# A change to a kernel

A Trainium2 kernel in Tile. Each change is traced through the code before it is run; then its result is given, and at the end why.

## The inputs

From the reference program:

~~~python
D_MODEL = 1024
BATCH = 1
SEQ = 1024
DEPTH = 2
HEAD_DIM = 64
A_HEADS = 6
A_NOPE = 64
A_ROPE = 32
A_V = 64
Q_LORA = 768
KV_LORA = 256
ROPE_THETA = 10000.0
B_HEADS = 6
DILATED_PATTERNS = ((128, 1), (512, 4), (2048, 16))
C_HEADS = 4
IDX_HEADS = 8
IDX_DIM = 64
TOPK_MAX = 256
Q_BLOCK = 128
A_WIDTH = A_HEADS * A_V
B_WIDTH = B_HEADS * HEAD_DIM
C_WIDTH = C_HEADS * HEAD_DIM
MIX_WIDTH = A_WIDTH + B_WIDTH + C_WIDTH
N_ALIBI = B_HEADS + C_HEADS
SPLIT_SIZES = (Q_LORA, KV_LORA, A_ROPE,
               B_WIDTH, B_WIDTH, B_WIDTH,
               C_WIDTH, C_WIDTH, C_WIDTH,
               IDX_HEADS * IDX_DIM, IDX_DIM, IDX_HEADS,
               MIX_WIDTH)
IN_WIDTH = sum(SPLIT_SIZES)
SPLIT_POINTS = [int(v) for v in np.cumsum(SPLIT_SIZES)[:-1]]
ALPHA = (2 * DEPTH) ** 0.25
BETA = (8 * DEPTH) ** -0.25
kernel_name = "hybrid_mla_dilated_dsa_deepnorm"
F32 = jnp.float32
_drawn_inputs = setup_inputs
def setup_inputs(seed: int = 0) -> dict:
    key = jax.random.key(seed)
    ks = jax.random.split(key, 14)
    nrm = jax.random.normal
    return {
        "x": nrm(ks[0], (BATCH, SEQ, D_MODEL), F32),
        "c": nrm(ks[1], (BATCH, D_MODEL), F32),
        "w_ada": nrm(ks[2], (DEPTH, D_MODEL, 3 * D_MODEL), F32) * (0.1 * D_MODEL ** -0.5),
        "b_ada": nrm(ks[3], (DEPTH, 3 * D_MODEL), F32) * 0.02,
        "w_in": nrm(ks[4], (DEPTH, D_MODEL, IN_WIDTH), F32) * D_MODEL ** -0.5,
        "q_norm_g": 1.0 + 0.02 * nrm(ks[5], (DEPTH, Q_LORA), F32),
        "kv_norm_g": 1.0 + 0.02 * nrm(ks[6], (DEPTH, KV_LORA), F32),
        "w_uq": nrm(ks[7], (DEPTH, Q_LORA, A_HEADS * (A_NOPE + A_ROPE)), F32) * Q_LORA ** -0.5,
        "w_uk": nrm(ks[8], (DEPTH, KV_LORA, A_HEADS * A_NOPE), F32) * KV_LORA ** -0.5,
        "w_uv": nrm(ks[9], (DEPTH, KV_LORA, A_HEADS * A_V), F32) * KV_LORA ** -0.5,
        "w_out": nrm(ks[10], (DEPTH, MIX_WIDTH, D_MODEL), F32) * (BETA * MIX_WIDTH ** -0.5),
        "ln_g": 1.0 + 0.02 * nrm(ks[11], (DEPTH, D_MODEL), F32),
        "ln_b": 0.02 * nrm(ks[12], (DEPTH, D_MODEL), F32),
    }
def setup_inputs(seed=0):
    import zlib
    import numpy as np
    out = dict(_drawn_inputs(seed))
    spreads = {}
    factors = {'b_ada': 6.647, 'q_norm_g': 8.0, 'kv_norm_g': 8.0, 'w_uq': 2.985, 'w_uk': 3.328}
    for name, (base, spread) in spreads.items():
        noise = np.random.default_rng([zlib.crc32(name.encode()), seed]).standard_normal(out[name].shape)
        drawn = base * np.exp(spread * noise) if base else spread * noise
        out[name] = __import__('jax').numpy.asarray(drawn.astype(out[name].dtype))
    for name, factor in factors.items():
        out[name] = (out[name] * factor).astype(out[name].dtype)
    return out
~~~

## The kernel

This version passes the check below.

~~~python
import numpy as np
from contextlib import ExitStack
import concourse.bass as bass
import concourse.tile as tile
from concourse import mybir
from concourse._compat import with_exitstack
F32 = mybir.dt.float32
F32R = mybir.dt.float32r
BF16 = mybir.dt.bfloat16
I32 = mybir.dt.int32
AF = mybir.ActivationFunctionType
OP = mybir.AluOpType
AX = mybir.AxisListType
PSUM = bass.MemoryType.PSUM
DRAM = bass.MemoryType.DRAM
DEPTH = 2
D = 1024
S = 1024
P = 128
NB = 8
ALPHA = float((2 * DEPTH) ** 0.25)
NEG = -1.0e30
LOW = -3.0e38
IDX_LEN = [(qb + 1) * P for qb in range(2, NB)]
IDX_OFF = [sum(IDX_LEN[:i]) for i in range(len(IDX_LEN))]
IDX_TOT = sum(IDX_LEN)
NSEL = len(IDX_LEN)
SEL_ACT = (1, 2, 5)
SLOPES = [2.0 ** (-8.0 * (i + 1) / 10.0) for i in range(10)]
DEBUG = None
def pieces(n):
    if n <= 512:
        return [(0, n)]
    w = -(-n // 256) * P
    return [(0, w), (w, n - w)]
class Ring:
    def __init__(self, tiles):
        self.tiles, self.n = list(tiles), 0
    def next(self):
        t = self.tiles[self.n % len(self.tiles)]
        self.n += 1
        return t
@with_exitstack
def trunk(ctx: ExitStack, tc: tile.TileContext, a, out):
    nc = tc.nc
    pe, act, dve, pool, sp = nc.tensor, nc.scalar, nc.vector, nc.gpsimd, nc.sync
    sb = ctx.enter_context(tc.tile_pool(name="sb", bufs=1))
    small = ctx.enter_context(tc.tile_pool(name="small", bufs=3))
    ps_p = ctx.enter_context(tc.tile_pool(name="ps_p", bufs=2, space=PSUM))
    ps_s = ctx.enter_context(tc.tile_pool(name="ps_s", bufs=3, space=PSUM))
    ps_t = ctx.enter_context(tc.tile_pool(name="ps_t", bufs=2, space=PSUM))
    ps_o = ctx.enter_context(tc.tile_pool(name="ps_o", bufs=1, space=PSUM))
    dr = ctx.enter_context(tc.tile_pool(name="dr", bufs=1, space=DRAM))
    def tap(name, ap):
        if DEBUG is not None:
            DEBUG(nc, sp, name, ap)
    def mark(label):
        if DEBUG is not None:
            DEBUG.mark(nc, label)
    H = [sb.tile([P, 1024], F32R, name=f"h{i}") for i in range(16)]
    QK = Ring(sb.tile([P, 1024], F32R, name=f"qk{i}") for i in range(8))
    W = Ring(sb.tile([P, 1024], F32R, name=f"w{i}") for i in range(4))
    V = sb.tile([P, 6 * 1024], F32R, name="v")
    PT = Ring(sb.tile([P, 2, 512], F32R, name=f"pt{i}") for i in range(2))
    WR = Ring(sb.tile([P, 1024], F32, name=f"wr{i}") for i in range(2))
    PR = Ring(sb.tile([P, 512], F32, name=f"pr{i}") for i in range(6))
    BI = Ring(sb.tile([P, 1024], F32, name=f"bi{i}") for i in range(2))
    G = Ring(sb.tile([P, 1024], F32, name=f"g{i}") for i in range(2))
    RW = Ring(sb.tile([P, 512], F32, name=f"rw{i}") for i in range(2))
    acc = sb.tile([P, IDX_TOT], F32, name="acc")
    AC = [acc[:, IDX_TOT - (i + 1) * 1024:IDX_TOT - i * 1024] for i in range(4)]
    scr = sb.tile([P, 1024], mybir.dt.uint8, name="scr")
    scr8 = sb.tile([P, 1024], mybir.dt.uint8, name="scr8")
    o_ps = ps_o.tile([P, 2, 256], F32, name="O")
    ident = sb.tile([P, P], F32, name="ident")
    identb = sb.tile([P, P], BF16, name="identb")
    causb = sb.tile([P, P], BF16, name="causb")
    causf = sb.tile([P, P], F32, name="causf")
    ones = sb.tile([P, 1], F32, name="ones")
    sp.dma_start(ident, a["ident"])
    sp.dma_start(causf, a["causf"])
    dve.tensor_copy(identb, ident)
    dve.tensor_scalar(causb, causf, 0.0, NEG, OP.is_lt, OP.mult)
    dve.memset(ones, 1.0)
    mhalf = sb.tile([P, 1], F32, name="mhalf")
    dve.memset(mhalf, -0.5)
    wi = sb.tile([P, NB, 8], F32, name="wi")
    cs = sb.tile([P, 8], F32, name="cs")
    ccol = sb.tile([P, 8], F32, name="ccol")
    shift = sb.tile([P, 8], F32, name="shift")
    scale1 = sb.tile([P, 8], F32, name="scale1")
    gq = sb.tile([P, 6], F32, name="gq")
    gkv = sb.tile([P, 2], F32, name="gkv")
    scq = sb.tile([P, NB], F32, name="scq")
    cnt = sb.tile([P, NSEL], F32, name="cnt")
    cnt0 = sb.tile([P, NSEL], F32, name="cnt0")
    pas = sb.tile([P, NSEL], F32, name="pas")
    tv = sb.tile([P, NSEL], F32, name="tv")
    Xn = sb.tile([P, NSEL], I32, name="Xn")
    K1 = sb.tile([P, NSEL], I32, name="K1")
    K2 = sb.tile([P, NSEL], I32, name="K2")
    for b in range(NSEL):
        dve.memset(tv[:, b:b + 1], 255.5 if b not in SEL_ACT else 511.5 - IDX_LEN[b])
    Kb = sb.tile([P, NSEL], I32, name="Kb")
    Xb = sb.tile([P, NSEL], I32, name="Xb")
    mb = sb.tile([P, NSEL], I32, name="mb")
    thr = sb.tile([P, NSEL], I32, name="thr")
    y_d = [dr.tile([P, 1024], F32, name=f"y_d{i}") for i in range(8)]
    ga_d = [dr.tile([P, 1024], F32, name=f"ga_d{i}") for i in range(3)]
    cq_d = [dr.tile([P, 1024], F32, name=f"cq_d{i}") for i in range(8)]
    kr_d = dr.tile([32, 1024], F32, name="kr_d")
    g1_d = [dr.tile([1, 1024], F32, name=f"g1_d{i}") for i in range(DEPTH)]
    x1_d = [dr.tile([P, 1024], F32, name=f"x1_d{i}") for i in range(NB)]
    def bc(t):
        return t.bitcast(F32)
    def split_w(src, n, ring=None, lo_eng=None, raw=None):
        raw = raw if raw is not None else WR.next()
        hi, lo = (ring or W).next(), (ring or W).next()
        sp.dma_start(raw[:, :n], src)
        act.activation(hi[:, :n], raw[:, :n], AF.Copy)
        (lo_eng or pool).tensor_tensor(lo[:, :n], raw[:, :n], bc(hi[:, :n]), OP.subtract)
        return hi, lo
    def chain(ps, items):
        for i, (l, r) in enumerate(items):
            pe.matmul(ps, lhsT=l, rhs=r, start=(i == 0), stop=(i == len(items) - 1))
    def three(wh, wl, ah, al):
        return [(wh, ah), (wh, al), (wl, ah)]
    def project(wh, wl, nk, acts, evac):
        for half in range(2):
            cols = slice(half * 512, half * 512 + 512)
            ps = ps_p.tile([P, 512], F32, name="pj")
            items = []
            for k in range(nk):
                ws = slice(k * P, (k + 1) * P)
                items += three(wh[:, ws], wl[:, ws], acts[k][0][:, cols], acts[k][1][:, cols])
            chain(ps, items)
            evac(half, cols, ps)
    HA = [(H[2 * k], H[2 * k + 1]) for k in range(8)]
    def w_chunk(l, i):
        return split_w(a["wt"][l, i], 1024)
    def evac_q(Q, ps, cols, odd):
        r0, r1 = (64, 0) if odd else (0, 64)
        act.activation(Q[r0:r0 + 64, cols], ps[r0:r0 + 64], AF.Copy)
        dve.tensor_tensor(Q[r1:r1 + 64, cols], ps[r0:r0 + 64], bc(Q[r0:r0 + 64, cols]), OP.subtract)
    def evac_k(Kh, Kl, ps, cols):
        act.activation(Kh[64:128, cols], ps[64:128], AF.Copy)
        dve.tensor_tensor(Kl[64:128, cols], ps[64:128], bc(Kh[64:128, cols]), OP.subtract)
    def dup_k(Kh, Kl):
        pool.dma_start(Kh[0:64, :], Kh[64:128, :])
        pool.dma_start(Kl[0:64, :], Kl[64:128, :])
    def silu_gate(dst, ps):
        act.activation(dst, ps, AF.Tanh, scale=0.5)
        dve.scalar_tensor_tensor(dst, dst, 1.0, ps, OP.add, OP.mult)
    sp.dma_start(ccol, a["c"])
    act.activation(cs, ccol, AF.Tanh, scale=0.5)
    dve.scalar_tensor_tensor(cs, cs, 1.0, ccol, OP.add, OP.mult)
    dve.tensor_scalar(cs, cs, 0.5, None, OP.mult)
    def ada(l, t, wr, accum):
        mark("ada")
        dve.memset(accum, 0.0)
        sp.dma_start(accum[0:1, :], a["b_ada"][l, t])
        for k in range(8):
            w = wr.next()
            sp.dma_start(w, a["w_ada"][l, t, k])
            dve.scalar_tensor_tensor(accum, w, cs[:, k:k + 1], accum, OP.mult, OP.add)
    def part_sums(dst, src):
        for n in range(2):
            ps = ps_t.tile([P, 4, P], F32, name="T")
            for j in range(4):
                pe.transpose(ps[:, j, :], src[:, (4 * n + j) * P:(4 * n + j + 1) * P], ident)
            dve.tensor_reduce(dst[:, 4 * n:4 * n + 4], ps, AX.X, OP.add)
    def ada_row(l, accum):
        for n in range(2):
            ps = ps_t.tile([P, 512], F32, name="T")
            pe.matmul(ps[0:1, :], lhsT=ones, rhs=accum[:, n * 512:(n + 1) * 512], start=True, stop=True)
            act.activation(accum[0:1, n * 512:(n + 1) * 512], ps[0:1, :], AF.Identity, bias=1.0)
        sp.dma_start(g1_d[l], accum[0:1, :])
    def softmax(qb, banks, bias, scale):
        n = (qb + 1) * P
        mx = small.tile([P, 2], F32, name="mx")
        den = small.tile([P, 2], F32, name="den")
        out = []
        for i, (o, w) in enumerate(pieces(n)):
            p = PR.next()
            if bias is not None:
                c = (NB - 1 - qb) * P + o
                dve.tensor_tensor_reduce(p[:, :w], banks[i][:, :w], bias[:, c:c + w], 1.0,
                                         mx[:, 0:1] if i else LOW, OP.add, OP.max, accum_out=mx[:, i:i + 1])
            else:
                dve.tensor_scalar(p[:, :w], banks[i][:, :w], 1.0, None, OP.mult, OP.max, accum_out=mx[:, i:i + 1])
            out.append((p, o, w))
        m = mx[:, len(out) - 1:len(out)]
        if bias is not None:
            sc = scale
            dve.tensor_scalar(m, m, -scale, None, OP.mult)
        else:
            sc = scale[:, qb:qb + 1]
            if len(out) > 1:
                dve.tensor_tensor(m, m, mx[:, 0:1], OP.max)
            dve.tensor_scalar(m, m, sc, -1.0, OP.mult, OP.mult)
        for i, (p, o, w) in enumerate(out):
            act.activation(p[:, :w], p[:, :w], AF.Exp, bias=m, scale=sc, accum_out=den[:, i:i + 1])
        d = den[:, 0:1]
        if len(out) > 1:
            dve.tensor_tensor(d, d, den[:, 1:2], OP.add)
        dve.reciprocal(d, d)
        for p, o, w in out:
            pool.tensor_scalar(p[:, :w], p[:, :w], d, 0.5, OP.mult, OP.mult)
        def block(kb):
            p, o, w = out[0] if kb * P < out[0][2] else out[1]
            return p[:, kb * P - o:kb * P - o + P]
        return block
    def attend(lab, passes, vt, mask, bias, scale, y, r0):
        for g in range(NB // 2):
            p = []
            mark(f"S{lab}.{g}")
            for qb in (2 * g, 2 * g + 1):
                n = (qb + 1) * P
                banks = []
                for o, w in pieces(n):
                    ps = ps_s.tile([P, 512], F32, name="S")
                    ms = mask(qb, o, w, n)
                    tot = len(passes) + len(ms)
                    for i, (q, k) in enumerate(passes):
                        pe.matmul(ps[:, :w], lhsT=q[:, qb * P:(qb + 1) * P], rhs=k[:, o:o + w],
                                  start=(i == 0), stop=(i == tot - 1))
                    for i, (m, mo, mw) in enumerate(ms):
                        pe.matmul(ps[:, mo:mo + mw], lhsT=identb, rhs=m, start=False, stop=(i == len(ms) - 1))
                    banks.append(ps)
                p.append(softmax(qb, banks, bias, scale))
            o = o_ps[:, g % 2, :]
            mark(f"PV{lab}.{g}")
            for kp in range(g + 1):
                t = ps_t.tile([P, 512], F32, name="T")
                full = kp < g
                at = [(0, 0, 0), (0, 1, 128), (1, 1, 256)] if not full else \
                     [(0, 0, 0), (0, 1, 128), (1, 0, 256), (1, 1, 384)]
                for kk, j, c in at:
                    pe.transpose(t[:, c:c + P], p[j](2 * kp + kk), ident)
                n = len(at) * P
                pt = PT.next()
                act.activation(pt[:, 0, :n], t[:, :n], AF.Copy)
                dve.tensor_tensor(pt[:, 1, :n], t[:, :n], bc(pt[:, 0, :n]), OP.subtract)
                for kk in range(2):
                    kb = 2 * kp + kk
                    if kk == 1 and not full:
                        oc, pc = slice(128, 256), slice(256, 384)
                    else:
                        oc, pc = slice(0, 256), slice(kk * 256, kk * 256 + 256)
                    for e in range(2):
                        pe.matmul(o[:, oc], lhsT=vt(kb), rhs=pt[:, e, pc], start=(kb == 0 and e == 0),
                                  stop=(kb == 2 * g + 1 and e == 1), skip_group_check=True)
            s = small.tile([P, 256], F32, name="osum", bufs=2)
            lo = s[64 - r0:128 - r0]
            act.activation(lo, o[64:128, :], AF.Copy)
            dve.tensor_tensor(s[r0:r0 + 64], o[0:64, :], lo, OP.add)
            yc = y[r0:r0 + 64, g * 256:(g + 1) * 256]
            pool.tensor_tensor(yc, yc, s[r0:r0 + 64], OP.mult)
    def causal(qb, o, w, n):
        return [(causb, w - P, P)] if o + w == n else []
    KK, QI, BQK, CQK, GA, GB, GC, CKV, CQ = 0, 1, 5, 11, 15, 18, 21, 23, 25
    def natural(tb, wk, n0, n, k0=0):
        ps = ps_p.tile([P, 512], F32, name="pj")
        tok = slice(tb * P, (tb + 1) * P)
        items = []
        for k, (wh, wl) in enumerate(wk):
            ah, al = HA[k0 + k]
            items += [(ah[:, tok], wh), (al[:, tok], wh), (ah[:, tok], wl)]
        chain(ps[:, :n], items)
        return ps
    def evac_v(ps, tb, heads, to):
        Vv = V.rearrange("p (h t c) -> p t h c", h=6, t=NB)
        dst = Vv[:, tb, to:to + heads, :]
        src = ps[:, :heads * 64].rearrange("p (h c) -> p h c", h=heads)
        act.activation(dst[:, :, 0:64], src, AF.Copy)
        dve.tensor_tensor(dst[:, :, 64:128], src, bc(dst[:, :, 0:64]), OP.subtract)
    def vblk(h):
        return lambda kb: V[:, h * 1024 + kb * P:h * 1024 + (kb + 1) * P]
    def mod_h(src, half, k, f):
        cols = slice(half * 512, half * 512 + 512)
        dve.tensor_scalar(f, src, scale1[:, k:k + 1], shift[:, k:k + 1], OP.mult, OP.add)
        act.activation(HA[k][0][:, cols], f, AF.Copy)
        (pool if k % 2 else dve).tensor_tensor(HA[k][1][:, cols], f, bc(HA[k][0][:, cols]), OP.subtract)
    def stage_vb(l, raws=None):
        mark("VBw")
        wv = []
        for k in range(4):
            hi, lo = split_w(a["wvb"][l, k], 784, ring=QK, raw=raws and raws.next())
            for j in range(2):
                wv.append((hi[:, j * 392:(j + 1) * 392], lo[:, j * 392:(j + 1) * 392]))
        return wv
    def indexer(l, wv):
        mark("VB")
        for tb in range(NB):
            ps = natural(tb, wv, 0, 392)
            evac_v(ps, tb, 6, 0)
            dve.tensor_scalar(wi[:, tb, :], ps[:, 384:392], float(8 ** -0.5), 0.125, OP.mult, OP.mult)
        mark("KK")
        wh, wl = w_chunk(l, KK)
        Kh, Kl = QK.next(), QK.next()
        QI_SLOTS = Ring([QK.next() for _ in range(6)])
        ct = BI.next()
        sp.dma_start(ct, a["rope"][1])
        def evac(half, cols, ps):
            evac_k(Kh, Kl, ps, cols)
            kr, krs = RW.next(), PR.next()
            dve.tensor_tensor(kr[0:32, :], ps[0:32], ct[0:32, cols], OP.mult)
            dve.tensor_tensor(krs[0:32, :], ps[32:64], ct[32:64, cols], OP.mult)
            pool.tensor_tensor(kr[0:32, :], kr[0:32, :], krs[0:32, :], OP.add)
            sp.dma_start(kr_d[:, cols], kr[0:32, :])
        project(wh, wl, 8, HA, evac)
        dup_k(Kh, Kl)
        for j in range(4):
            mark(f"qi{j}")
            wh, wl = w_chunk(l, QI + j)
            Q = [QI_SLOTS.next(), QI_SLOTS.next()]
            def evac(half, cols, ps):
                evac_q(Q[0], ps, cols, False)
                evac_q(Q[1], ps, cols, True)
            project(wh, wl, 8, HA, evac)
            for e in range(2):
                h = 2 * j + e
                mark(f"idx{h}")
                for b in range(NSEL):
                    qb, n = b + 2, IDX_LEN[b]
                    for o, w in pieces(n):
                        ps = ps_s.tile([P, 512], F32, name="S")
                        chain(ps[:, :w], [(Q[e][:, qb * P:(qb + 1) * P], K[:, o:o + w]) for K in (Kh, Kl)])
                        t = PR.next()
                        act.activation(t[:, :w], ps[:, :w], AF.Relu)
                        A = acc[:, IDX_OFF[b] + o:IDX_OFF[b] + o + w]
                        if h == 0:
                            dve.tensor_scalar(A, t[:, :w], wi[:, qb, h:h + 1], None, OP.mult)
                        else:
                            dve.scalar_tensor_tensor(A, t[:, :w], wi[:, qb, h:h + 1], A, OP.mult, OP.add)
        for b in range(NSEL):
            d = acc[:, IDX_OFF[b] + IDX_LEN[b] - P:IDX_OFF[b] + IDX_LEN[b]]
            dve.tensor_tensor(d, d, causf, OP.min)
        tap(f"acc{l}", acc)
    def scores(b):
        return acc[:, IDX_OFF[b]:IDX_OFF[b] + IDX_LEN[b]]
    def count(b, op, t, dst):
        s = 0.0 if t is None else t[:, b:b + 1].bitcast(F32)
        dve.tensor_scalar(scr8[:, :IDX_LEN[b]], scores(b), s, None, op, OP.add, accum_out=dst[:, b:b + 1])
    def select(l):
        groups = []
        for b in range(NSEL):
            if groups and (b in SEL_ACT) == groups[-1][2] :
                groups[-1][1] = b + 1
            else:
                groups.append([b, b + 1, b in SEL_ACT])
        mark("bisect")
        dve.memset(Kb, 0)
        for b in range(NSEL):
            count(b, OP.is_ge, None, cnt0)
        dve.tensor_scalar(Xb, cnt0, 255.5, -1.0, OP.is_lt, OP.mult)
        dve.tensor_scalar(Xn, Xb, -(1 << 31), None, OP.bitwise_xor)
        for g0, g1, on_act in groups:
            c = slice(g0, g1)
            for bit in range(30, -1, -1):
                dve.scalar_tensor_tensor(thr[:, c], Kb[:, c], 1 << bit, (Xn if on_act else Xb)[:, c],
                                         OP.bitwise_or, OP.bitwise_xor)
                for b in range(g0, g1):
                    if on_act:
                        act.activation(scr[:, :IDX_LEN[b]], scores(b), AF.Sign, bias=thr[:, b:b + 1].bitcast(F32),
                                       accum_out=cnt[:, b:b + 1])
                    else:
                        count(b, OP.is_ge, thr, cnt)
                if on_act:
                    dve.tensor_tensor(pas[:, c], cnt[:, c], tv[:, c], OP.is_gt)
                    dve.tensor_scalar(mb[:, c], pas[:, c], float(1 << bit), None, OP.mult)
                else:
                    dve.tensor_scalar(mb[:, c], cnt[:, c], 255.5, float(1 << bit), OP.is_gt, OP.mult)
                dve.tensor_tensor(Kb[:, c], Kb[:, c], mb[:, c], OP.bitwise_or)
        dve.tensor_scalar(K1, Kb, 0xFFFF, None, OP.bitwise_and)
        dve.tensor_scalar(K1, K1, 1.0, None, OP.add)
        dve.tensor_scalar(K2, Kb, 16, None, OP.logical_shift_right)
        dve.tensor_scalar(mb, K1, 16, None, OP.logical_shift_right)
        dve.tensor_tensor(K2, K2, mb, OP.add)
        dve.tensor_scalar(K2, K2, 16, None, OP.logical_shift_left)
        dve.tensor_scalar(K1, K1, 0xFFFF, None, OP.bitwise_and)
        dve.tensor_tensor(K1, K1, K2, OP.bitwise_or)
        dve.tensor_tensor(thr, K1, Xb, OP.bitwise_xor)
        dve.memset(cnt, 0.0)
        for b in SEL_ACT:
            count(b, OP.is_ge, thr, cnt)
        dve.tensor_scalar(mb, cnt, 255.5, -1.0, OP.is_gt, OP.mult)
        dve.tensor_tensor(K1, K1, Kb, OP.bitwise_xor)
        dve.tensor_tensor(K1, K1, mb, OP.bitwise_and)
        dve.tensor_tensor(Kb, Kb, K1, OP.bitwise_xor)
        dve.tensor_tensor(thr, Kb, Xb, OP.bitwise_xor)
        dve.memset(cnt, 256.0)
        for b in SEL_ACT:
            count(b, OP.is_gt, None, cnt)
        dve.tensor_scalar(pas, cnt0, 255.5, None, OP.is_gt)
        dve.scalar_tensor_tensor(pas, cnt, 255.5, pas, OP.is_lt, OP.mult)
        dve.tensor_scalar(mb, pas, 1.0, None, OP.subtract)
        dve.tensor_tensor(thr, thr, mb, OP.bitwise_and)
        tap(f"thr{l}", thr.bitcast(F32))
        mark("mask")
        for b in range(NSEL):
            n, A = IDX_LEN[b], scores(b)
            v = thr[:, b:b + 1].bitcast(F32)
            count(b, OP.is_gt, thr, cnt)
            need = small.tile([P, 1], F32, name="need")
            dve.tensor_scalar(need, cnt[:, b:b + 1], -1.0, 256.0, OP.mult, OP.add)
            dve.tensor_scalar(scr[:, :n], A, v, None, OP.is_equal)
            last = 0.0
            for o, w in pieces(n):
                cu = PR.next()
                dve.tensor_tensor_scan(cu[:, :w], scr[:, o:o + w], scr[:, o:o + w], last, OP.add, OP.bypass)
                lastc = small.tile([P, 1], F32, name="lastc")
                if o + w < n:
                    dve.tensor_copy(lastc, cu[:, w - 1:w])
                    last = lastc
                dve.scalar_tensor_tensor(scr[:, o:o + w], cu[:, :w], need, scr[:, o:o + w], OP.is_le, OP.mult)
            dve.scalar_tensor_tensor(scr[:, :n], A, v, scr[:, :n], OP.is_gt, OP.add)
            dve.tensor_scalar(msk(b), scr[:, :n], 1.0, -NEG, OP.subtract, OP.mult)
    def msk(b):
        return acc[:, IDX_OFF[b] // 2:(IDX_OFF[b] + IDX_LEN[b]) // 2].bitcast(BF16)
    def selected(qb, o, w, n):
        if qb < 2:
            return causal(qb, o, w, n)
        return [(msk(qb - 2)[:, o:o + w], 0, w)]
    def heads_bc(l, first, nh, gate0, y0, bias0, mask, extra=None):
        q, gates = {}, {}
        def proj(h):
            mark(f"proj{'C' if extra else 'B'}{h}")
            wh, wl = w_chunk(l, first + h)
            Q, Kh, Kl = QK.next(), QK.next(), QK.next()
            def evac(half, cols, ps):
                evac_q(Q, ps, cols, False)
                evac_k(Kh, Kl, ps, cols)
            project(wh, wl, 8, HA, evac)
            dup_k(Kh, Kl)
            q[h] = [(Q, Kh), (Q, Kl)]
            if h % 2 == 0:
                wh, wl = w_chunk(l, gate0 + h // 2)
                gt = gates[h // 2] = G.next()
                project(wh, wl, 8, HA, lambda half, cols, ps: silu_gate(gt[:, cols], ps))
        proj(0)
        if extra:
            extra()
        proj(1)
        for h in range(nh):
            bias = BI.next()
            sp.dma_start(bias, a["bias"][bias0 + h])
            y = gates[h // 2]
            attend(f'{"C" if extra else "B"}{h}', q[h], vblk(h), mask, bias, 0.125, y, (h % 2) * 64)
            if h % 2 == 1:
                sp.dma_start(y_d[y0 + h // 2], y)
                tap(f"y{l}_{y0 + h // 2}", y)
            if h + 2 < nh:
                proj(h + 2)
    def values_c(l):
        mark("VC")
        wv = []
        for k in range(2):
            hi, lo = split_w(a["wvc"][l, k], 1024)
            for j in range(4):
                wv.append((hi[:, j * 256:(j + 1) * 256], lo[:, j * 256:(j + 1) * 256]))
        for tb in range(NB):
            evac_v(natural(tb, wv, 0, 256), tb, 4, 0)
    def latents(l):
        for i in range(8):
            mark(f"lat{i}")
            wh, wl = w_chunk(l, CKV + i)
            def evac(half, cols, ps):
                raw = RW.next()
                act.activation(raw, ps, AF.Copy)
                sp.dma_start(cq_d[i][:, cols], raw)
            project(wh, wl, 8, HA, evac)
        for i in range(3):
            mark(f"ga{i}")
            wh, wl = w_chunk(l, GA + i)
            def evac(half, cols, ps):
                raw = RW.next()
                silu_gate(raw, ps)
                sp.dma_start(ga_d[i][:, cols], raw)
            project(wh, wl, 8, HA, evac)
    def norm_r(dst, src, n, eps, mul):
        dve.tensor_scalar(dst, src, 1.0 / n, eps, OP.mult, OP.add)
        pool.tensor_tensor(dst, dst, mhalf.to_broadcast(list(dst.shape)), OP.pow)
        if mul != 1.0:
            dve.tensor_scalar(dst, dst, mul, None, OP.mult)
    def mla(l):
        sp.dma_start(gq, a["gq"][l])
        sp.dma_start(gkv, a["gkv"][l])
        CK = HA[0:2]
        CA = HA[2:8]
        rk = small.tile([P, NB], F32, name="rk", bufs=1)
        def squares(sums, raw, i):
            if i == 0:
                act.activation(sums, raw, AF.Square)
            else:
                act.activation(raw, raw, AF.Square)
                pool.tensor_tensor(sums, sums, raw, OP.add)
        mark("ckv")
        sums = AC[0]
        for i in range(2):
            raw = WR.next()
            sp.dma_start(raw, cq_d[i])
            squares(sums, raw, i)
        part_sums(rk, sums)
        norm_r(rk, rk, 256, 1e-6, 1.0)
        r = []
        for n in range(2):
            r.append(ps_s.tile([P, 512], F32, name="S"))
            for j in range(4):
                tb = 4 * n + j
                pe.transpose(r[n][:, j * P:(j + 1) * P], rk[:, tb:tb + 1].to_broadcast([P, P]), ident)
        for i in range(2):
            raw = WR.next()
            sp.dma_start(raw, cq_d[i])
            for n in range(2):
                c = slice(n * 512, n * 512 + 512)
                dve.scalar_tensor_tensor(raw[:, c], raw[:, c], gkv[:, i:i + 1], r[n], OP.mult, OP.mult)
            act.activation(CK[i][0], raw, AF.Copy)
            dve.tensor_tensor(CK[i][1], raw, bc(CK[i][0]), OP.subtract)
            tap(f"ckv{l}_{i}", raw)
        mark("VA")
        wh, wl = split_w(a["wuv"][l], 768)
        def values(h0, nh, to):
            for tb in range(NB):
                ps = ps_p.tile([P, 512], F32, name="pj")
                tok = slice(tb * P, (tb + 1) * P)
                items = []
                for k in range(2):
                    ws = slice(k * 384 + h0 * 64, k * 384 + (h0 + nh) * 64)
                    items += [(CK[k][0][:, tok], wh[:, ws]), (CK[k][1][:, tok], wh[:, ws]), (CK[k][0][:, tok], wl[:, ws])]
                chain(ps[:, :nh * 64], items)
                evac_v(ps, tb, nh, to)
        values(0, 2, 4)
        values(2, 4, 0)
        mark("cq")
        sums = AC[1]
        for i in range(6):
            raw = WR.next()
            sp.dma_start(raw, cq_d[2 + i])
            act.activation(CA[i][0], raw, AF.Copy, scale=gq[:, i:i + 1])
            dve.scalar_tensor_tensor(CA[i][1], raw, gq[:, i:i + 1], bc(CA[i][0]), OP.mult, OP.subtract)
            squares(sums, raw, i)
        part_sums(scq, sums)
        norm_r(scq, scq, 768, 1e-6, float(96 ** -0.5))
        tap(f"scq{l}", scq)
        mark("krA")
        KA = [[QK.next(), QK.next()], [QK.next(), QK.next()]]
        QA = Ring([QK.next() for _ in range(4)])
        kr = WR.next()
        for i in range(4):
            sp.dma_start(kr[i * 32:(i + 1) * 32, :], kr_d)
        for e in range(2):
            rr = slice(64, 128) if e == 0 else slice(0, 64)
            act.activation(KA[e][0][rr, :], kr[rr, :], AF.Copy)
            dve.tensor_tensor(KA[e][1][rr, :], kr[rr, :], bc(KA[e][0][rr, :]), OP.subtract)
        ct = []
        for e in range(2):
            ct.append(BI.next())
            sp.dma_start(ct[e], a["rope"][e])
        kraw = AC[0]
        def keys(p):
            mark(f"uk{p}")
            wh, wl = split_w(a["wuk"][l, p], 256)
            def evac(half, cols, ps):
                act.activation(kraw[:, cols], ps, AF.Copy)
            project(wh, wl, 2, CK, evac)
        def key(h):
            e = h % 2
            rr = slice(0, 64) if e == 0 else slice(64, 128)
            act.activation(KA[e][0][rr, :], kraw[rr, :], AF.Copy)
            dve.tensor_tensor(KA[e][1][rr, :], kraw[rr, :], bc(KA[e][0][rr, :]), OP.subtract)
        def query(h):
            mark(f"uq{h}")
            wh, wl = split_w(a["wuq"][l, h], 768)
            Q = QA.next(), QA.next()
            def evac(half, cols, ps):
                raw = PR.next()
                dve.tensor_tensor(raw, ps, ct[h % 2][:, cols], OP.mult)
                act.activation(Q[0][:, cols], raw, AF.Copy)
                pool.tensor_tensor(Q[1][:, cols], raw, bc(Q[0][:, cols]), OP.subtract)
            project(wh, wl, 6, CA, evac)
            return Q
        q, y = {}, {}
        keys(0)
        key(0)
        q[0] = query(0)
        for h in range(6):
            if h % 2 == 0:
                key(h + 1)
            elif h < 5:
                keys((h + 1) // 2)
                key(h + 1)
            if h < 5:
                q[h + 1] = query(h + 1)
            if h % 2 == 0:
                y[h // 2] = G.next()
                sp.dma_start(y[h // 2], ga_d[h // 2])
            Kh, Kl = KA[h % 2]
            Qh, Ql = q[h]
            attend(f'A{h}', [(Qh, Kh), (Ql, Kh), (Qh, Kl)], vblk((h + 4) % 6), causal, None, scq, y[h // 2], (h % 2) * 64)
            if h % 2 == 1:
                sp.dma_start(y_d[h // 2], y[h // 2])
                tap(f"y{l}_{h // 2}", y[h // 2])
    def out_proj(l):
        last = l == DEPTH - 1
        mark("wo")
        order = [3, 4, 5, 6, 7, 0, 1, 2]
        wo = {}
        slots = Ring(W.tiles + [V[:, i * 1024:(i + 1) * 1024] for i in range(6)] + QK.tiles)
        for k in order:
            wo[k] = split_w(a["w_out"][l, k], 1024, ring=slots, lo_eng=dve)
        Y = {}
        for k in order:
            raw = WR.next()
            sp.dma_start(raw, y_d[k])
            hi, lo = HA[k]
            act.activation(hi, raw, AF.Copy)
            dve.tensor_tensor(lo, raw, bc(hi), OP.subtract)
            Y[k] = (hi, lo)
        g1, lg, lb = [RW.next(), RW.next()], BI.next(), BI.next()
        for n in range(2):
            sp.dma_start(g1[n], g1_d[l][:, n * 512:(n + 1) * 512].to_broadcast([P, 512]))
        sp.dma_start(lg, a["ln_g"][l].to_broadcast([P, 1024]))
        sp.dma_start(lb, a["ln_b"][l].to_broadcast([P, 1024]))
        X = Ring(AC)
        xs = []
        for tb in range(NB):
            tok = slice(tb * P, (tb + 1) * P)
            xr = G.next()
            mark(f"out{tb}")
            sp.dma_start(xr, a["x"][tb] if l == 0 else x1_d[tb])
            r = X.next()
            st = small.tile([P, 2, 6], F32, name="st")
            for n in range(2):
                cols = slice(n * 512, (n + 1) * 512)
                ps = (ps_p if n else ps_s).tile([P, 512], F32, name="pj" if n else "S")
                items = []
                for k in order:
                    yh, yl = Y[k]
                    w0, w1 = wo[k]
                    items += [(yh[:, tok], w0[:, cols]), (yl[:, tok], w0[:, cols]), (yh[:, tok], w1[:, cols])]
                chain(ps, items)
                dve.tensor_tensor(r[:, cols], ps, g1[n], OP.mult)
                dve.scalar_tensor_tensor(r[:, cols], xr[:, cols], ALPHA, r[:, cols], OP.mult, OP.add)
                dve.bn_stats(st[:, n, :], r[:, cols])
            mv = small.tile([P, 2], F32, name="mv")
            dve.bn_aggr(mv, st)
            rs = small.tile([P, 1], F32, name="rs")
            dve.tensor_scalar(rs, mv[:, 1:2], 1e-5, None, OP.add)
            pool.tensor_tensor(rs, rs, mhalf, OP.pow)
            dve.tensor_scalar(r, r, mv[:, 0:1], rs, OP.subtract, OP.mult)
            pool.tensor_tensor(r, r, lg, OP.mult)
            pool.tensor_tensor(r, r, lb, OP.add)
            if last:
                sp.dma_start(out[tb], r)
                continue
            sp.dma_start(x1_d[tb], r)
            tap(f"x1_{tb}", r)
            xs.append(r)
            if tb % 4 == 3:
                mark("hT")
                for k in range(8):
                    t = ps_t.tile([P, 512], F32, name="T")
                    for j in range(4):
                        pe.transpose(t[:, j * P:(j + 1) * P], xs[j][:, k * P:(k + 1) * P], ident)
                    mod_h(t, tb // 4, k, PR.next())
                xs = []
    xh = Ring(PR.tiles + RW.tiles)
    raw0 = []
    for k in range(8):
        raw0.append(xh.next())
        sp.dma_start(raw0[k], a["xt"][k, :, 0:512])
    start = Ring([*WR.tiles, *G.tiles, *BI.tiles])
    ada(0, 1, start, AC[0])
    ada(0, 0, start, AC[1])
    part_sums(scale1, AC[0])
    dve.tensor_scalar(scale1, scale1, 1.0, None, OP.add)
    part_sums(shift, AC[1])
    wv = stage_vb(0, Ring(AC[2:]))
    mark("h0")
    for k in range(8):
        mod_h(raw0[k], 0, k, raw0[k])
    for k in range(8):
        raw = xh.next()
        sp.dma_start(raw, a["xt"][k, :, 512:1024])
        mod_h(raw, 1, k, raw)
    for l in range(DEPTH):
        tap(f"h{l}", bc(HA[3][0]))
        indexer(l, wv)
        heads_bc(l, BQK, 6, GB, 3, 0, lambda *_: [])
        latents(l)
        select(l)
        heads_bc(l, CQK, 4, GC, 6, 6, selected, extra=lambda: values_c(l))
        mla(l)
        if l + 1 < DEPTH:
            more = Ring(AC[2:])
            for n in range(DEPTH):
                ada(n, 2, more, AC[1])
                ada_row(n, AC[1])
            ada(1, 1, more, AC[1])
            part_sums(scale1, AC[1])
            dve.tensor_scalar(scale1, scale1, 1.0, None, OP.add)
            ada(1, 0, more, AC[1])
            part_sums(shift, AC[1])
        out_proj(l)
        if l + 1 < DEPTH:
            wv = stage_vb(l + 1)
def consts():
    f = np.float32
    ident = np.eye(P, dtype=f)
    i, j = np.arange(P)[:, None], np.arange(P)[None, :]
    causf = np.where(j <= i, f(3.0e38), f(LOW)).astype(f)
    pos = np.arange(S, dtype=f)
    freqs = (f(10000.0) ** (-np.arange(0, 32, 2, dtype=f) / f(32))).astype(f)
    ang = (freqs[:, None] * pos[None, :]).astype(f)
    cos, sin = np.cos(ang).astype(f), np.sin(ang).astype(f)
    rot = np.concatenate([cos, cos, -sin, sin], 0)
    one = np.ones((64, S), f)
    rope = np.stack([np.concatenate([one, rot], 0), np.concatenate([rot, one], 0)])
    d = np.arange(P)[:, None] + (NB - 1) * P - np.arange(NB * P)[None, :]
    c = (d <= 128).astype(np.float64) + ((d <= 512) & (d % 4 == 0)) + (d % 16 == 0)
    logc = np.where((d >= 0) & (c > 0), np.log(np.maximum(c, 1.0)), -np.inf)
    bias = []
    for h in range(10):
        s = f(SLOPES[h])
        b = -(np.float64(s) * d)
        if h < 6:
            b = b + logc
        b = 8.0 * b
        bias.append(np.where(np.isfinite(b), b, NEG).astype(f))
    return {"ident": ident, "causf": causf, "rope": rope, "bias": np.stack(bias)}
def layout(x, c, w_ada, b_ada, w_in, q_norm_g, kv_norm_g, w_uq, w_uk, w_uv, w_out, ln_g, ln_b):
    L = DEPTH
    C = np.ascontiguousarray
    o = {"cq": 0, "ckv": 768, "kr": 1024, "qb": 1056, "kb": 1440, "vb": 1824, "qc": 2208, "kc": 2464, "vc": 2720,
         "qi": 2976, "ki": 3488, "wi": 3552, "g": 3560}
    r = np.arange
    ch = [np.concatenate([o["kr"] + r(32), o["kr"] + 16 + r(16), o["kr"] + r(16), o["ki"] + r(64)])]
    ch += [o["qi"] + i * P + r(P) for i in range(4)]
    ch += [np.concatenate([o["qb"] + h * 64 + r(64), o["kb"] + h * 64 + r(64)]) for h in range(6)]
    ch += [np.concatenate([o["qc"] + h * 64 + r(64), o["kc"] + h * 64 + r(64)]) for h in range(4)]
    ch += [o["g"] + i * P + r(P) for i in range(8)]
    ch += [o["ckv"] + i * P + r(P) for i in range(2)]
    ch += [o["cq"] + i * P + r(P) for i in range(6)]
    w = w_in.reshape(L, 8, P, -1)
    wt = np.stack([w[:, :, :, i].transpose(0, 2, 1, 3).reshape(L, P, 1024) for i in ch], 1)
    vb = w[:, :, :, np.concatenate([o["vb"] + r(384), o["wi"] + r(8)])]
    wvb = vb.reshape(L, 4, 2, P, 392).transpose(0, 1, 3, 2, 4).reshape(L, 4, P, 784)
    vc = w[:, :, :, o["vc"] + r(256)]
    wvc = vc.reshape(L, 2, 4, P, 256).transpose(0, 1, 3, 2, 4).reshape(L, 2, P, 1024)
    uq = w_uq.reshape(L, 6, P, 6, 96)
    n, ro = r(64), 64 + r(32)
    sw = np.concatenate([ro[16:], ro[:16]])
    even, odd = np.concatenate([n, ro, sw]), np.concatenate([ro, sw, n])
    wuq = np.stack([uq[:, :, :, h, :][..., odd if h % 2 else even].transpose(0, 2, 1, 3).reshape(L, P, 768)
                    for h in range(6)], 1)
    wuk = w_uk.reshape(L, 2, P, 3, P).transpose(0, 3, 2, 1, 4).reshape(L, 3, P, 256)
    wuv = w_uv.reshape(L, 2, P, 384).transpose(0, 2, 1, 3).reshape(L, P, 768)
    return {
        "x": C(x.reshape(NB, P, D)), "xt": C(x.reshape(S, D).T.reshape(8, P, S)),
        "c": C(c.reshape(8, P).T), "w_ada": C(w_ada.reshape(L, 8, P, 3, 1024).transpose(0, 3, 1, 2, 4)),
        "b_ada": C(b_ada.reshape(L, 3, 1, 1024)), "wt": C(wt), "wvb": C(wvb), "wvc": C(wvc), "wuq": C(wuq),
        "wuk": C(wuk), "wuv": C(wuv), "w_out": C(w_out.reshape(L, 8, P, 1024)),
        "gq": C(q_norm_g.reshape(L, 6, P).transpose(0, 2, 1)), "gkv": C(kv_norm_g.reshape(L, 2, P).transpose(0, 2, 1)),
        "ln_g": C(ln_g.reshape(L, 1, 1024)), "ln_b": C(ln_b.reshape(L, 1, 1024)),
    }
def kernel(**inputs):
    import concourse.bacc as bacc
    from concourse.bass_utils import run_bass_kernel_spmd
    host = layout(**{k: np.asarray(v) for k, v in inputs.items()}) | consts()
    nc = bacc.Bacc("TRN2", target_bir_lowering=False, num_devices=1)
    arrays, args = {}, {}
    for name, v in host.items():
        arrays[f"in_{name}_dram"] = v
        args[name] = nc.dram_tensor(f"in_{name}_dram", v.shape, mybir.dt.from_np(v.dtype), kind="ExternalInput").ap()
    out = nc.dram_tensor("out_0_dram", (NB, P, D), F32, kind="ExternalOutput").ap()
    with tile.TileContext(nc) as tc:
        trunk(tc, args, out)
    r = run_bass_kernel_spmd(nc, [arrays], core_ids=[0])
    return r.results[0]["out_0_dram"].reshape(1, S, D)
~~~

## The check

Each version is built for the chip and then run in the instruction-level simulator with its race detector on. The run must end, and the outputs must be finite and agree with the reference within bounds. A version can fail by a data race, a semaphore race, a deadlock, NaN or inf, wrong values, a read of memory that it has not written, or a refusal by the build. The simulator fills memory that was never written with NaN and refuses most reads of bytes that still belong to an earlier tile. Tile gives a tile its slot at its first write; tiles of one tag take their slots in the order in which the code first writes them, while other ready work may be reordered; a deadlock over slots is found when the kernel is built. The race detector takes semaphore waits and drains, with what follows from them, as order. Queue order serves between TensorE's matmuls and transposes, except in the row-tile case below; on another engine it does not order a compute instruction's write after an earlier compute instruction's read, whatever the distance. It also counts as data races, when nothing orders them, two engines on one PSUM bank and 32-partition quadrant, reads included; two matmuls from different row tiles of one tiling mode into one bank and quadrant; and two Pool instructions in which different Q7 cores both read or both write the same 16 partitions, the cores being counted from each operand's start partition. A wait on an engine's compute instruction covers its earlier compute instructions. Most reads of SBUF or PSUM bytes last written under another tensor's name are refused, padding included.

## Change 1, to the kernel above

~~~diff
--- before.py
+++ after.py
@@ -25,7 +25,7 @@
 IDX_OFF = [sum(IDX_LEN[:i]) for i in range(len(IDX_LEN))]
 IDX_TOT = sum(IDX_LEN)
 NSEL = len(IDX_LEN)
-SEL_ACT = (1, 2, 5)
+SEL_ACT = (3, 4, 5)
 SLOPES = [2.0 ** (-8.0 * (i + 1) / 10.0) for i in range(10)]
 DEBUG = None
 def pieces(n):
@@ -165,13 +165,13 @@
             dve.scalar_tensor_tensor(accum, w, cs[:, k:k + 1], accum, OP.mult, OP.add)
     def part_sums(dst, src):
         for n in range(2):
-            ps = ps_t.tile([P, 4, P], F32, name="T")
+            ps = ps_p.tile([P, 4, P], F32, name="pj")
             for j in range(4):
                 pe.transpose(ps[:, j, :], src[:, (4 * n + j) * P:(4 * n + j + 1) * P], ident)
             dve.tensor_reduce(dst[:, 4 * n:4 * n + 4], ps, AX.X, OP.add)
     def ada_row(l, accum):
         for n in range(2):
-            ps = ps_t.tile([P, 512], F32, name="T")
+            ps = ps_p.tile([P, 512], F32, name="pj")
             pe.matmul(ps[0:1, :], lhsT=ones, rhs=accum[:, n * 512:(n + 1) * 512], start=True, stop=True)
             act.activation(accum[0:1, n * 512:(n + 1) * 512], ps[0:1, :], AF.Identity, bias=1.0)
         sp.dma_start(g1_d[l], accum[0:1, :])
@@ -210,8 +210,8 @@
             p, o, w = out[0] if kb * P < out[0][2] else out[1]
             return p[:, kb * P - o:kb * P - o + P]
         return block
-    def attend(lab, passes, vt, mask, bias, scale, y, r0):
-        for g in range(NB // 2):
+    def attend(lab, passes, vt, mask, bias, scale, y, r0, order=(0, 1, 2, 3), done=None):
+        for g in order:
             p = []
             mark(f"S{lab}.{g}")
             for qb in (2 * g, 2 * g + 1):
@@ -256,6 +256,8 @@
             dve.tensor_tensor(s[r0:r0 + 64], o[0:64, :], lo, OP.add)
             yc = y[r0:r0 + 64, g * 256:(g + 1) * 256]
             pool.tensor_tensor(yc, yc, s[r0:r0 + 64], OP.mult)
+            if done:
+                done(g)
     def causal(qb, o, w, n):
         return [(causb, w - P, P)] if o + w == n else []
     KK, QI, BQK, CQK, GA, GB, GC, CKV, CQ = 0, 1, 5, 11, 15, 18, 21, 23, 25
@@ -343,19 +345,13 @@
         s = 0.0 if t is None else t[:, b:b + 1].bitcast(F32)
         dve.tensor_scalar(scr8[:, :IDX_LEN[b]], scores(b), s, None, op, OP.add, accum_out=dst[:, b:b + 1])
     def select(l):
-        groups = []
-        for b in range(NSEL):
-            if groups and (b in SEL_ACT) == groups[-1][2] :
-                groups[-1][1] = b + 1
-            else:
-                groups.append([b, b + 1, b in SEL_ACT])
         mark("bisect")
         dve.memset(Kb, 0)
         for b in range(NSEL):
             count(b, OP.is_ge, None, cnt0)
         dve.tensor_scalar(Xb, cnt0, 255.5, -1.0, OP.is_lt, OP.mult)
         dve.tensor_scalar(Xn, Xb, -(1 << 31), None, OP.bitwise_xor)
-        for g0, g1, on_act in groups:
+        for g0, g1, on_act in ((0, SEL_ACT[0], False), (SEL_ACT[0], NSEL, True)):
             c = slice(g0, g1)
             for bit in range(30, -1, -1):
                 dve.scalar_tensor_tensor(thr[:, c], Kb[:, c], 1 << bit, (Xn if on_act else Xb)[:, c],
@@ -422,8 +418,8 @@
         if qb < 2:
             return causal(qb, o, w, n)
         return [(msk(qb - 2)[:, o:o + w], 0, w)]
-    def heads_bc(l, first, nh, gate0, y0, bias0, mask, extra=None):
-        q, gates = {}, {}
+    def heads_bc(l, first, nh, gate0, y0, bias0, mask, extra=None, after=None):
+        q, gates, r = {}, {}, None
         def proj(h):
             mark(f"proj{'C' if extra else 'B'}{h}")
             wh, wl = w_chunk(l, first + h)
@@ -452,6 +448,9 @@
                 tap(f"y{l}_{y0 + h // 2}", y)
             if h + 2 < nh:
                 proj(h + 2)
+            if h == 1 and after:
+                r = after()
+        return r
     def values_c(l):
         mark("VC")
         wv = []
@@ -483,11 +482,10 @@
         pool.tensor_tensor(dst, dst, mhalf.to_broadcast(list(dst.shape)), OP.pow)
         if mul != 1.0:
             dve.tensor_scalar(dst, dst, mul, None, OP.mult)
-    def mla(l):
+    CK, CA = HA[0:2], HA[2:8]
+    def latents_back(l):
         sp.dma_start(gq, a["gq"][l])
         sp.dma_start(gkv, a["gkv"][l])
-        CK = HA[0:2]
-        CA = HA[2:8]
         rk = small.tile([P, NB], F32, name="rk", bufs=1)
         def squares(sums, raw, i):
             if i == 0:
@@ -505,7 +503,7 @@
         norm_r(rk, rk, 256, 1e-6, 1.0)
         r = []
         for n in range(2):
-            r.append(ps_s.tile([P, 512], F32, name="S"))
+            r.append(ps_p.tile([P, 512], F32, name="pj"))
             for j in range(4):
                 tb = 4 * n + j
                 pe.transpose(r[n][:, j * P:(j + 1) * P], rk[:, tb:tb + 1].to_broadcast([P, P]), ident)
@@ -518,20 +516,6 @@
             act.activation(CK[i][0], raw, AF.Copy)
             dve.tensor_tensor(CK[i][1], raw, bc(CK[i][0]), OP.subtract)
             tap(f"ckv{l}_{i}", raw)
-        mark("VA")
-        wh, wl = split_w(a["wuv"][l], 768)
-        def values(h0, nh, to):
-            for tb in range(NB):
-                ps = ps_p.tile([P, 512], F32, name="pj")
-                tok = slice(tb * P, (tb + 1) * P)
-                items = []
-                for k in range(2):
-                    ws = slice(k * 384 + h0 * 64, k * 384 + (h0 + nh) * 64)
-                    items += [(CK[k][0][:, tok], wh[:, ws]), (CK[k][1][:, tok], wh[:, ws]), (CK[k][0][:, tok], wl[:, ws])]
-                chain(ps[:, :nh * 64], items)
-                evac_v(ps, tb, nh, to)
-        values(0, 2, 4)
-        values(2, 4, 0)
         mark("cq")
         sums = AC[1]
         for i in range(6):
@@ -543,6 +527,21 @@
         part_sums(scq, sums)
         norm_r(scq, scq, 768, 1e-6, float(96 ** -0.5))
         tap(f"scq{l}", scq)
+        mark("VA")
+        def values(h0, nh, to):
+            wh, wl = split_w(a["wuv"][l], 768)
+            for tb in range(NB):
+                ps = ps_p.tile([P, 512], F32, name="pj")
+                tok = slice(tb * P, (tb + 1) * P)
+                items = []
+                for k in range(2):
+                    ws = slice(k * 384 + h0 * 64, k * 384 + (h0 + nh) * 64)
+                    items += [(CK[k][0][:, tok], wh[:, ws]), (CK[k][1][:, tok], wh[:, ws]), (CK[k][0][:, tok], wl[:, ws])]
+                chain(ps[:, :nh * 64], items)
+                evac_v(ps, tb, nh, to)
+        values(0, 2, 4)
+        return values
+    def mla(l, values, background):
         mark("krA")
         KA = [[QK.next(), QK.next()], [QK.next(), QK.next()]]
         QA = Ring([QK.next() for _ in range(4)])
@@ -584,23 +583,31 @@
         keys(0)
         key(0)
         q[0] = query(0)
+        key(1)
+        q[1] = query(1)
+        values(2, 4, 0)
         for h in range(6):
-            if h % 2 == 0:
-                key(h + 1)
-            elif h < 5:
-                keys((h + 1) // 2)
-                key(h + 1)
-            if h < 5:
-                q[h + 1] = query(h + 1)
             if h % 2 == 0:
                 y[h // 2] = G.next()
                 sp.dma_start(y[h // 2], ga_d[h // 2])
             Kh, Kl = KA[h % 2]
             Qh, Ql = q[h]
-            attend(f'A{h}', [(Qh, Kh), (Ql, Kh), (Qh, Kl)], vblk((h + 4) % 6), causal, None, scq, y[h // 2], (h % 2) * 64)
+            def done(g, yt=y[h // 2], yo=HA[h // 2], c=None):
+                c = c or slice(g * 256, g * 256 + 256)
+                act.activation(yo[0][:, c], yt[:, c], AF.Copy)
+                pool.tensor_tensor(yo[1][:, c], yt[:, c], bc(yo[0][:, c]), OP.subtract)
+            attend(f'A{h}', [(Qh, Kh), (Ql, Kh), (Qh, Kl)], vblk((h + 4) % 6), causal, None, scq, y[h // 2],
+                   (h % 2) * 64, (3, 2, 1, 0), done if h in (3, 5) else None)
             if h % 2 == 1:
-                sp.dma_start(y_d[h // 2], y[h // 2])
                 tap(f"y{l}_{h // 2}", y[h // 2])
+            if h < 4:
+                if h % 2 == 0:
+                    keys(h // 2 + 1)
+                    if h == 2:
+                        done(0, y[0], HA[0], slice(0, 1024))
+                key(h + 2)
+                q[h + 2] = query(h + 2)
+            background(h)
     def out_proj(l):
         last = l == DEPTH - 1
         mark("wo")
@@ -609,14 +616,13 @@
         slots = Ring(W.tiles + [V[:, i * 1024:(i + 1) * 1024] for i in range(6)] + QK.tiles)
         for k in order:
             wo[k] = split_w(a["w_out"][l, k], 1024, ring=slots, lo_eng=dve)
-        Y = {}
-        for k in order:
+        Y = HA
+        for k in order[:5]:
+            mark("yload")
             raw = WR.next()
             sp.dma_start(raw, y_d[k])
-            hi, lo = HA[k]
-            act.activation(hi, raw, AF.Copy)
-            dve.tensor_tensor(lo, raw, bc(hi), OP.subtract)
-            Y[k] = (hi, lo)
+            act.activation(Y[k][0], raw, AF.Copy)
+            dve.tensor_tensor(Y[k][1], raw, bc(Y[k][0]), OP.subtract)
         g1, lg, lb = [RW.next(), RW.next()], BI.next(), BI.next()
         for n in range(2):
             sp.dma_start(g1[n], g1_d[l][:, n * 512:(n + 1) * 512].to_broadcast([P, 512]))
@@ -690,18 +696,22 @@
         heads_bc(l, BQK, 6, GB, 3, 0, lambda *_: [])
         latents(l)
         select(l)
-        heads_bc(l, CQK, 4, GC, 6, 6, selected, extra=lambda: values_c(l))
-        mla(l)
-        if l + 1 < DEPTH:
-            more = Ring(AC[2:])
-            for n in range(DEPTH):
-                ada(n, 2, more, AC[1])
-                ada_row(n, AC[1])
-            ada(1, 1, more, AC[1])
-            part_sums(scale1, AC[1])
-            dve.tensor_scalar(scale1, scale1, 1.0, None, OP.add)
-            ada(1, 0, more, AC[1])
-            part_sums(shift, AC[1])
+        values = heads_bc(l, CQK, 4, GC, 6, 6, selected, extra=lambda: values_c(l), after=lambda: latents_back(l))
+        more = Ring(AC[2:])
+        def background(h):
+            if l or h > 3:
+                return
+            if h < 2:
+                ada(h, 2, more, AC[1])
+                ada_row(h, AC[1])
+            elif h == 2:
+                ada(1, 1, more, AC[1])
+                part_sums(scale1, AC[1])
+                dve.tensor_scalar(scale1, scale1, 1.0, None, OP.add)
+            else:
+                ada(1, 0, more, AC[1])
+                part_sums(shift, AC[1])
+        mla(l, values, background)
         out_proj(l)
         if l + 1 < DEPTH:
             wv = stage_vb(l + 1)
~~~

### Trace

1. Hunks in order.
- `SEL_ACT` becomes (3, 4, 5); `tv` follows it.
- `part_sums` and `ada_row` move from `ps_t`/"T" to `ps_p`/"pj".
- `attend` gains `order` and `done`.
- `select` gets two fixed groups.
- `heads_bc` gains `after`, called at h == 1, and returns its result.
- `mla` is divided: `latents_back` (its `r` tiles now "pj") writes `HA`, `AC[0]`, `AC[1]` and V blocks 4 and 5; `mla` takes `values` and `background`.
- The head loop has a two-head lookahead and runs g as 3, 2, 1, 0; `done` writes `HA[0..2]`.
- `out_proj` loads only `order[:5]`, with `Y = HA`.
- The ada work moves into `background(h)`.

2. Selection. `IDX_LEN` is 384, 512, 640, 768, 896, 1024. The tuple `((0, 3, False), (3, 6, True))` covers 0..5 once and agrees with `SEL_ACT`. For b = 3, `tv` is 511.5 − 768 = −256.5. With pos scores above and neg below, pos − neg = 2·pos − 768, which exceeds −256.5 exactly when pos ≥ 256. For b = 4 it is −384.5, which works likewise. A single exact tie gives 511 instead of 512, so `Kb` can stop one short. The K1 = Kb + 1 carry arithmetic, then `for b in SEL_ACT: count(b, OP.is_ge, thr, cnt)`, repairs that over the same tuple.

3. Are the other `cnt` columns harmful there? `dve.memset(cnt, 0.0)` makes mb 0 for b = 0..2, so they keep `Kb`. In the zero test `dve.memset(cnt, 256.0)` makes their `is_lt` false. Both groups write disjoint columns of `thr`, `Kb`, `mb`, and the ACT group uses `Xn`, whose flipped sign is the subtraction. Zero thresholds for b = 3, 4 go through that zero test. Values hold.

4. PSUM. Pools hold 2 + 3 + 2 + 1 = 8 banks, unchanged. A [P, 4, P] F32 tile is 2048 B, one bank. In `latents_back` two `part_sums` tiles come first, then `r[0]` and `r[1]` hold both pj slots. Could another pj be needed before they are released? Their last readers are the `scalar_tensor_tensor` lines for i = 0 and 1, which need only `raw` from WR and `gkv`. The next pj comes in `part_sums(scq, sums)`, later in the code. No slot cycle arises.

5. When does `after` run? At h = 0 `proj(2)` is emitted; at h = 1 `proj(3)`, then `after`. `nh` is 4, and gate 1 was projected in `proj(2)`. So the last reader of the modulated `HA` precedes the writes to `CK` and `CA`. `attend` for heads 2 and 3 reads QK tiles, V, bias and masks, not `HA`.

6. Does the early work cut into live masks? `IDX_TOT` is 4224, so masks as BF16 occupy F32 columns 0..2111. `AC[0]` is 3200..4223 and `AC[1]` is 2176..3199, both clear of them. `AC[2]` (1152..2175) and `AC[3]` (128..1151) do overlap the masks, but `more` is first used inside `mla`, after every C attend.

7. V. `values(0, 2, 4)` writes blocks 4 and 5 while C heads 2, 3 still read blocks 2, 3. The last readers of 4, 5 were B heads. `values(2, 4, 0)` is emitted in `mla`, after all C heads. A head 0 reads block (0+4)%6 = 4, head 1 block 5, head 2 block 0. `wh, wl` are now split inside `values`, so the W ring cannot leave a stale pair between the two calls.

8. The head loop by hand. Before it: `keys(0)`, `key(0)`, `query(0)`, `key(1)`, `query(1)`. QA has four tiles: q[0] takes 0, 1 and q[1] takes 2, 3. After attend 0: `keys(1)`, `key(2)` into KA[0], `query(2)` into QA 0, 1, whose reader was attend 0. After attend 1: `key(3)` from kraw rows 64..127, still pair 1, and `query(3)` into QA 2, 3. After attend 2: `keys(2)`, `key(4)`, `query(4)`. After attend 3: `key(5)`, `query(5)`. kraw is `AC[0]`, which `background` never names. Each `keys` follows the last `key` of the previous pair. `ct` takes both BI tiles and nothing else takes BI before `query(5)`.

9. Does `done` overwrite live latents? `HA[0]` is `CK[0]`; its last reader is `keys(2)`, printed just before `done(0, y[0], HA[0], slice(0, 1024))`. `HA[1]` is written during attend 3, again after `keys(2)`. `HA[2]` is `CA[0]`; it is written in attend 5, after `query(5)`. G has two tiles: y[2] at h = 4 reuses y[0]'s, already copied at h = 2. Layer 1 runs the same sequence.

10. Is `y` complete when copied? For h = 3, rows 0..63 came from head 2, and rows 64..127 of column block g are multiplied just before `done(g)`. The loop visits all four g. y[0] is finished by head 1. The default arguments bind `y[h // 2]` and `HA[h // 2]` per trip. The new Pool subtract is SBUF only. It reads what the Pool multiply at start partition 64 wrote, perhaps with other Q7 cores; the Trainium skill says that such a pair needs a semaphore wait. It is a tracked read after write, for which Tile emits the wait.

11. Reversed g. `o_ps` is one bank and halves go 1, 0, 1, 0. The first matmul for kb = 0 always covers `slice(0, 256)` with `start`. By the Trainium skill's PSUM page this clears bits of the whole bank but no data, and the other half's group has already stopped. ACT and DVE reads of that bank against later PE writes are serialised by the bank-level tracking. For g = 3 the four PR tiles 0..3 are followed by 4, 5, 0, 1 after their transposes.

12. Background, only when l = 0. h = 0 and 1 fill `g1_d[0]` and `g1_d[1]`; h = 2 gives `scale1` with its +1; h = 3 gives `shift`. All precede `out_proj(0)`, and layer 1 only reads `g1_d[1]`. `AC[1]` held the cq sums, already consumed.

13. `out_proj`. `order[:5]` is 3..7; these `y_d` tiles are written by the B heads (3..5) and C heads (6, 7). `Y[0..2]` are `HA[0..2]`. `HA[3..7]` are overwritten after `query(5)`. `y_d[0..2]` are neither written nor read; an untouched tile also exists in `lastc` on a final piece, so this asks for no data. `values` is passed as a closure and `r` is local to `heads_bc`.

14. Weighing. No hunk leaves a stale or unwritten read, a slot cycle, an illegal operand or an altered formula. The riskiest new access is `done` writing into `HA[0..2]` while the lookahead still uses latents; it is closed by `keys(2)` before `done(0, ...)` and `query(5)` at the end of h = 3. A pass is expected, with small doubt left for the Pool accesses of differing start partition.

Verdict before the run: it passes the check (chance of passing: 88 in 100).

### Result

The version passed the check.

## Why change 1 passed

A near version produced NaN or inf:

~~~text
NonfiniteError: y_d1_162 has 131072 nan elements, 100%
~~~

From that version to this one:

~~~diff
--- before.py
+++ after.py
@@ -529,6 +529,6 @@
         tap(f"scq{l}", scq)
         mark("VA")
-        wh, wl = split_w(a["wuv"][l], 768)
         def values(h0, nh, to):
+            wh, wl = split_w(a["wuv"][l], 768)
             for tb in range(NB):
                 ps = ps_p.tile([P, 512], F32, name="pj")
@@ -593,10 +593,10 @@
             Kh, Kl = KA[h % 2]
             Qh, Ql = q[h]
-            def done(g, yt=y[h // 2], yo=HA[h // 2]):
-                c = slice(g * 256, g * 256 + 256)
+            def done(g, yt=y[h // 2], yo=HA[h // 2], c=None):
+                c = c or slice(g * 256, g * 256 + 256)
                 act.activation(yo[0][:, c], yt[:, c], AF.Copy)
                 pool.tensor_tensor(yo[1][:, c], yt[:, c], bc(yo[0][:, c]), OP.subtract)
             attend(f'A{h}', [(Qh, Kh), (Ql, Kh), (Qh, Kl)], vblk((h + 4) % 6), causal, None, scq, y[h // 2],
-                   (h % 2) * 64, (3, 2, 1, 0), done if h % 2 else None)
+                   (h % 2) * 64, (3, 2, 1, 0), done if h in (3, 5) else None)
             if h % 2 == 1:
                 tap(f"y{l}_{h // 2}", y[h // 2])
@@ -604,4 +604,6 @@
                 if h % 2 == 0:
                     keys(h // 2 + 1)
+                    if h == 2:
+                        done(0, y[0], HA[0], slice(0, 1024))
                 key(h + 2)
                 q[h + 2] = query(h + 2)
@@ -615,12 +617,11 @@
         for k in order:
             wo[k] = split_w(a["w_out"][l, k], 1024, ring=slots, lo_eng=dve)
-        Y = {}
-        for k in order:
+        Y = HA
+        for k in order[:5]:
+            mark("yload")
             raw = WR.next()
             sp.dma_start(raw, y_d[k])
-            hi, lo = HA[k]
-            act.activation(hi, raw, AF.Copy)
-            dve.tensor_tensor(lo, raw, bc(hi), OP.subtract)
-            Y[k] = (hi, lo)
+            act.activation(Y[k][0], raw, AF.Copy)
+            dve.tensor_tensor(Y[k][1], raw, bc(Y[k][0]), OP.subtract)
         g1, lg, lb = [RW.next(), RW.next()], BI.next(), BI.next()
         for n in range(2):
~~~

The place most easily broken is the handover of the A-head outputs to `out_proj`. The change deletes `sp.dma_start(y_d[h // 2], y[h // 2])`. The remaining stores, `sp.dma_start(y_d[y0 + h // 2], y)` with `y0` 3 and 6, fill only `y_d[3]` to `y_d[7]`. Outputs 0 to 2 reach `HA[0]` to `HA[2]` through `done`, and `Y = HA` uses them there. `for k in order[:5]` loads exactly 3, 4, 5, 6, 7, so no unwritten DRAM tile is read.

The near version kept `for k in order:` with `sp.dma_start(raw, y_d[k])`, although nothing stored tiles 0 to 2. The message reports `y_d1_162` with 131072 NaN elements, which is 128 × 1024, the whole tile. That fits memory never written. It names tile 1, while `order` reaches tile 0 first; likely this is scheduling or reporting order, which the message does not settle. Without the stop, that loop would also have overwritten the split tiles in `HA[0]` to `HA[2]` with the load (not run).

The deciding rule, NaN fill of unwritten memory, is the check's; which tiles have a writer comes from the code. On a chip the near version would read whatever DRAM held (not run).

The trace in hindsight. Step 13 decided it: it matched `order[:5]` to the tiles that B and C heads store and noted that `y_d[0..2]` are "neither written nor read". The recount agrees: stores go to 3 to 5 and 6 to 7. Steps 9 and 10 supply the other half, that `HA[0..2]` hold finished outputs. The masks ending at column 2111 and `AC[1]` starting at 2176 also recount correctly. The result settles step 14's doubt about Pool accesses of differing start partition for the simulator only. Step 10 rests on Tile emitting that wait, which no printed line shows.

To carry over. When a change removes a store to a DRAM tile and passes the data on chip instead, list the indices still stored and the indices still loaded, and require every loaded one to have a writer.
